# A change to a kernel

A Trainium2 kernel in raw Bass. Each change is traced through the code before it is run; then its result is given, and at the end why.

## The inputs

From the reference program:

~~~python
D_MODEL = 1024
BATCH = 1
SEQ = 128
DEPTH = 2
DEC_BATCH = 1
DEC_SEQ = 512
PAST_LEN = 128
GRID_W = 64
D_MIX = D_MODEL
D_ATTN = D_MIX // 2
D_CONV = D_MIX - D_ATTN
N_HEADS = 4
HEAD_DIM = D_ATTN // (2 * N_HEADS)
V_DIM = 2 * HEAD_DIM
CONV_W = 3
D_FF = 2816
ROPE_BASE = 10000.0
EPS = 1e-6
Q_BLOCK = 128
N_MOD = 6
D_IN = 3 * D_ATTN + 3 * D_CONV
SPLITS = (D_ATTN, 2 * D_ATTN, 3 * D_ATTN, 3 * D_ATTN + D_CONV, 3 * D_ATTN + 2 * D_CONV)
kernel_name = 'hybrid_diffattn_shortconv_dit_step'
_drawn_inputs = setup_inputs
def setup_inputs(seed: int = 0) -> dict:
    key = jax.random.key(seed)
    ks = jax.random.split(key, 24)
    f32 = jnp.float32
    nrm = lambda k, shape, s: jax.random.normal(k, shape, f32) * s
    return {
        'x_prompt': nrm(ks[0], (BATCH, SEQ, D_MODEL), 1.0),
        'x_sample': nrm(ks[1], (DEC_BATCH, DEC_SEQ, D_MODEL), 1.0),
        'cache_k': nrm(ks[2], (DEC_BATCH, DEPTH, PAST_LEN, N_HEADS, 2, HEAD_DIM), 1.0),
        'cache_v': nrm(ks[3], (DEC_BATCH, DEPTH, PAST_LEN, N_HEADS, V_DIM), 1.0),
        'c': nrm(ks[4], (DEC_BATCH, D_MODEL), 1.0),
        'c_ctx': nrm(ks[5], (D_MODEL,), 1.0),
        'w_mod': nrm(ks[6], (DEPTH, D_MODEL, N_MOD * D_MODEL), D_MODEL ** -0.5),
        'b_mod': nrm(ks[7], (DEPTH, N_MOD * D_MODEL), 0.02),
        'norm1_g': 1.0 + nrm(ks[8], (DEPTH, D_MODEL), 0.02),
        'w_in': nrm(ks[9], (DEPTH, D_MODEL, D_IN), D_MODEL ** -0.5),
        'q_norm_g': 1.0 + nrm(ks[10], (DEPTH, HEAD_DIM), 0.02),
        'k_norm_g': 1.0 + nrm(ks[11], (DEPTH, HEAD_DIM), 0.02),
        'lambda_q1': nrm(ks[12], (DEPTH, HEAD_DIM), 0.1),
        'lambda_k1': nrm(ks[13], (DEPTH, HEAD_DIM), 0.1),
        'lambda_q2': nrm(ks[14], (DEPTH, HEAD_DIM), 0.1),
        'lambda_k2': nrm(ks[15], (DEPTH, HEAD_DIM), 0.1),
        'subln_g': 1.0 + nrm(ks[16], (DEPTH, V_DIM), 0.02),
        'conv_w': nrm(ks[17], (DEPTH, CONV_W, D_CONV), CONV_W ** -0.5),
        'conv_norm_g': 1.0 + nrm(ks[18], (DEPTH, D_CONV), 0.02),
        'w_out': nrm(ks[19], (DEPTH, D_MIX, D_MODEL), D_MIX ** -0.5),
        'norm2_g': 1.0 + nrm(ks[20], (DEPTH, D_MODEL), 0.02),
        'w_up': nrm(ks[21], (DEPTH, D_MODEL, 2 * D_FF), D_MODEL ** -0.5),
        'ffn_conv_w': nrm(ks[22], (DEPTH, CONV_W, 2 * D_FF), CONV_W ** -0.5),
        'w_down': nrm(ks[23], (DEPTH, D_FF, D_MODEL), D_FF ** -0.5),
    }
def setup_inputs(seed=0):
    import zlib
    import numpy as np
    out = dict(_drawn_inputs(seed))
    spreads = {}
    factors = {'norm1_g': 2.932,
     'q_norm_g': 8.0,
     'lambda_q1': 3.171,
     'lambda_q2': 4.166,
     'lambda_k2': 5.615,
     'subln_g': 6.35,
     'conv_norm_g': 5.401,
     'norm2_g': 3.163}
    for name, (base, spread) in spreads.items():
        noise = np.random.default_rng([zlib.crc32(name.encode()), seed]).standard_normal(out[name].shape)
        drawn = base * np.exp(spread * noise) if base else spread * noise
        out[name] = __import__('jax').numpy.asarray(drawn.astype(out[name].dtype))
    for name, factor in factors.items():
        out[name] = (out[name] * factor).astype(out[name].dtype)
    return out
~~~

## The kernel

This version passes the check below. Parts that the changes do not touch are left out, as marked.

~~~python
import math
from contextlib import ExitStack
import concourse.bass as bass
import numpy as np
from concourse import mybir
F32 = mybir.dt.float32
F32R = mybir.dt.float32r
ALU = mybir.AluOpType
ACT = mybir.ActivationFunctionType
AX = mybir.AxisListType
ds = bass.ds
P = 128
D = 1024
KT = D // P
DEPTH = 2
SEQ, DEC, PAST = 128, 512, 128
NH, HD, VD = 4, 64, 128
D_ATTN = D_CONV = 512
FF = 2816
NMOD = 6
GRID_W = 64
EPS = 1e-6
SCALE = HD ** -0.5
T = 644
HALF = T // 2
C_PROMPT, C_SAMPLE = 1, 130
TOK_TILES = [C_PROMPT] + [C_SAMPLE + P * i for i in range(DEC // P)]
NT = len(TOK_TILES)
PIECES = [(C_PROMPT, SEQ, 0, C_PROMPT, 0), (C_SAMPLE, HALF - C_SAMPLE, 0, C_SAMPLE, 1),
          (HALF, C_SAMPLE + DEC - HALF, 1, 0, 1)]
TILE_CUTS = [(t, max(c0, h * HALF) - c0, min(c0 + P, (h + 1) * HALF) - max(c0, h * HALF), h, max(c0 - h * HALF, 0))
             for t, c0 in enumerate(TOK_TILES) for h in range(2) if max(c0, h * HALF) < min(c0 + P, (h + 1) * HALF)]
B_RMS = [(5, 6), (5, 6), (3, 4)]
B_SUM, C_SUM = 6, 400
N_KEY = PAST + DEC
TILE_SEQ = [0] + [1] * (DEC // P)
K_PROMPT, K_PAST, K_SAMPLE = 0, SEQ, SEQ + PAST
UC = 256
SLOT = KT * UC
QC, KH = 512, KT // 2
# ... lines 41 to 51 left out
BLK = KH * P
DW = 2 * P
MOD_PRE = 8
MOD_LAYER = 24
MOD_RING = MOD_LAYER - 8
# ... lines 57 to 63 stand in the diff
LAST = DEPTH - 1
GAP_A = [10] * LAST + [6]
def load_order(l):
    mod = [("mod", j) for j in range(MOD_LAYER)]
    split = [("split", n) for n in range(N_SPLIT)]
# ... lines 69 to 77 left out
ORDER = [load_order(l) for l in range(DEPTH)]
# ... lines 79 to 115 left out
V_BMOD, V_N1, V_N2, V_CONV, V_CNG, V_SUB, V_FFN = 0, 48, 56, 64, 76, 80, 128
# ... lines 117 to 119 left out
HALVES = 24
N_SMALL = 15
YT_BANKS = [6, 7, 0, 1, 3, 4, 2, 5, 6, 7]
YT_WAITS = {0: 4, 2: 6, 4: 7, NT: KT}
# ... lines 124 to 136 stand in the diff
    return 2 if h == GAP_A[l] + 1 else MOD_BANK
LAM_INIT = [0.8 - 0.6 * math.exp(-0.3 * i) for i in range(DEPTH)]
def hybrid_step(nc, x_prompt, x_sample, cache_k, cache_v, c_sample, c_ctx, w_mod, b_mod, norm1_g, w_in, q_norm_g,
                k_norm_g, lambda_q1, lambda_k1, lambda_q2, lambda_k2, subln_g, conv_w, conv_norm_g, w_out,
                norm2_g, w_up, ffn_conv_w, w_down, ident_in, rope_in, y_prompt, y_sample, new_k, new_v):
    ctx = ExitStack()
    with ctx:
        def sb(name, shape, dt=F32, scope=None):
            return (scope or ctx).enter_context(nc.sbuf_tensor(name, shape, dt))
        def sem(name):
            return ctx.enter_context(nc.semaphore(name))
        x = sb("x", [P, KT, T])
        raw_all = sb("raw_all", [P, 9 * BLK])
        early = ExitStack()
        pre_w = sb("pre_w", [P, MOD_PRE // 2, SLOT], scope=early)
# ... lines 152 to 158 left out
        tmp = sb("tmp", [P, 2, T])
        ident = sb("ident", [P, P])
        ones = sb("ones", [P, P])
        junk = sb("junk", [P, VD])
        rope = sb("rope", [P, 2, 4, HD])
        vecs = sb("vecs", [P, DEPTH, V_N])
        modv = sb("modv", [P, NMOD, KT, 2])
        gain = sb("gain", [P, KT, 2])
        cT = sb("cT", [P, KT, QUAD])
        mod_row = sb("mod_row", [P, 2 * UC])
        qkg = sb("qkg", [P, 2, DEPTH, HD])
        neglam = sb("neglam", [P, DEPTH])
        lam_s = sb("lam_s", [P, 4])
# ... lines 172 to 180 left out
        brow = sb("brow", [1, 768], scope=early)
        lamb = sb("lamb", [P, 4, DEPTH, HD], scope=early)
        lamp = sb("lamp", [P, 2, DEPTH, HD], scope=early)
        xsq = sb("xsq", [P, NT, D], scope=early)
        early.close()
        mix = ExitStack()
        h_hi = sb("h_hi", [P, KT, T], F32R, scope=mix)
        h_lo = sb("h_lo", [P, KT, T], F32R, scope=mix)
        first = ExitStack()
        mod_q = sb("mod_q", [P, 4, SLOT], scope=first)
        first.close()
        aT = sb("aT", [P, N_KEY], scope=mix)
        rope_q = sb("rope_q", [P, 2, 2, 4, HD], scope=mix)
        qT = sb("qT", [P, NH, NT * P], scope=mix)
        kT = sb("kT", [P, NH, K_SAMPLE + DEC], scope=mix)
        v = sb("v", [P, 6, D_ATTN], scope=mix)
# ... lines 197 to 202 stand in the diff
        rt = sb("rt", [P, 2, D_ATTN], scope=prep)
        kc = sb("kc", [P, D_ATTN], scope=prep)
        prep.close()
        stage = ExitStack()
        xin = sb("xin", [P, NT, D], scope=stage)
        stage.close()
        att = ExitStack()
        probs = sb("probs", [P, 2, 2, N_KEY], scope=att)
        o = sb("o", [P, ROUNDS, VD], scope=att)
        att.close()
        mix.close()
        mlp = ExitStack()
        hc_hi = sb("hc_hi", [P, KH, 4, HALF], F32R, scope=mlp)
        hc_lo = sb("hc_lo", [P, KH, 4, HALF], F32R, scope=mlp)
        early_gap = ExitStack()
# ... lines 218 to 223 left out
        gap.close()
        ub = sb("ub", [P, 2, T], scope=mlp)
        cen = tmp
        gt = sb("gt", [P, T], scope=mlp)
# ... lines 228 to 230 left out
        ub_held = sb("ub_held", [P, 2, T], scope=mlp)
        plain = ExitStack()
        g_early = sb("g_early", [P, 2, 2, T], scope=plain)
        hfull = sb("hfull", [P, KT, T], scope=plain)
        plain.close()
        gg = sb("gg", [P, CHUNKS[0], 2, T], F32R, scope=mlp)
        mlp.close()
# ... lines 238 to 244 stand in the diff
        raw_f = raw_all[:, :]
        raw_b = raw_all[:, :].rearrange("p (b n) -> p b n", n=BLK)
        whi_f, wlo_f = (t[:, :, :].rearrange("p b n -> p (b n)") for t in (w_hi, w_lo))
        whi_b, wlo_b = (t.rearrange("p (b n) -> p b n", n=BLK) for t in (whi_f, wlo_f))
        hb_hi, hb_lo = (t[:, :, :, :].rearrange("p k s n -> p k (s n)") for t in (hc_hi, hc_lo))
        hfv = hfull[:, :, :].rearrange("p k (h n) -> p k h n", h=2)
        mf = modv[:, :, :, :].rearrange("p v t s -> p (v t s)")
        raw_full = [sem("raw_full0"), sem("raw_full1")]
        pre_full = [sem("pre_full%d" % u) for u in range(MOD_PRE)]
        hi_done = [sem("hi_done0"), sem("hi_done1")]
        split_full = [sem("split_full0"), sem("split_full1")]
        unit_done = [sem("unit_done0"), sem("unit_done1")]
        mod_used = sem("mod_used")
        row_read, modT_full, mod_ready = sem("row_read"), sem("modT_full"), sem("mod_ready")
# ... lines 259 to 262 left out
        const_ready, silu_c, setup_full, setup_read = (sem("const_ready"), sem("silu_c"), sem("setup_full"),
                                                       sem("setup_read"))
        lam_ready, lam_exp, cT_ready = sem("lam_ready"), sem("lam_exp"), sem("cT_ready")
# ... lines 266 to 269 left out
        diag_ready, rb_full = sem("diag_ready"), sem("rb_full")
        tmp_ready, hh_ready, h_ready = sem("tmp_ready"), sem("hh_ready"), sem("h_ready")
        qkv_full, qkv_read, qsq_ready, qsum_ready, qrms_ready, qk_ready, qkT_full, qkT_read, v_ready = (
            sem(s) for s in ("qkv_full", "qkv_read", "qsq_ready", "qsum_ready", "qrms_ready", "qk_ready",
# ... lines 274 to 303 left out
        def usable(l, n):
            return l * SPLIT_SLOT + n // 2 + 2
# ... lines 306 to 316 left out
        def _(sp):
# ... lines 318 to 341 left out
            for l in range(DEPTH):
# ... lines 343 to 346 left out
                def split_unit(n):
                    if n < C_U + 6:
                        if n < C_U:
                            load(n % 2, w_in_v, l * KT + n % 2 * KH, KH, n // 2 * QC, QC)
                        else:
                            pair, kind = divmod(n - C_U, 3)
                            col = 3 * D_ATTN + D_CONV * (1, 2, 0)[kind] + pair * UC
# ... lines 354 to 449 left out
                def down_block(c, q):
# ... lines 451 to 459 left out
                    k0 = l * (FF // P) + CH0[c]
# ... lines 461 to 481 left out
        def _(pool):
# ... lines 483 to 486 left out
            for l in range(DEPTH):
# ... lines 488 to 493 left out
                pool.wait_ge(mod_used, MOD_LAYER * l + MOD_PRE + 4)
# ... lines 495 to 499 left out
                def add_block(dst, src, which):
                    pool.dma_start(raw_f[:, BLK * dst:BLK * (dst + 1)], raw_f[:, BLK * src:BLK * (src + 1)],
                                   accum_op=ALU.add).then_inc(sum_full[which], 16)
# ... lines 503 to 520 left out
            pool.wait_ge(out_done, 16 * DEPTH)
            pool.wait_ge(nk_out, 16 * DEPTH)
# ... lines 523 to 531 left out
        def _(pe):
            mm = nc.tensor.matmul
            def gemm(out, b, kt, width, col, mov_hi, mov_lo):
                wh = w_hi[:, b, 0:kt * width].rearrange("p (t n) -> p t n", n=width)
                wl = w_lo[:, b, 0:kt * width].rearrange("p (t n) -> p t n", n=width)
                for k in range(kt):
                    mm(out, wh[:, k, col:col + P], mov_hi(k), start=k == 0, stop=False)
                    mm(out, wh[:, k, col:col + P], mov_lo(k), start=False, stop=False)
                    ins = mm(out, wl[:, k, col:col + P], mov_hi(k), start=False, stop=k == kt - 1)
                return ins
            def mod_sum(l, h, u, b, landed_at):
                if b == "x" or b == "t":
                    pe.wait_ge(modx_full if b == "x" else modt_full, 32 * (l + 1))
                    wu = (mod_x if b == "x" else mod_t)[:, u, :].rearrange("p (t n) -> p t n", n=UC)
                    if b == "t" and u == 0:
                        pe.wait_ge(mod_ready, MOD_LAYER_G * l + h + MOD_PRE_G)
                elif b == "q":
                    pe.wait_ge(modq_full[2 * h + u], 16 * (l + 1))
                    wu = mod_q[:, 2 * h + u, :].rearrange("p (t n) -> p t n", n=UC)
# ... lines 551 to 557 stand in the diff
                else:
                    pe.wait_ge(raw_full[b], landed_at)
                    wu = raw[:, b, :].rearrange("p (t n) -> p t n", n=UC)
                    if u == 0:
                        pe.wait_ge(mod_ready, MOD_LAYER_G * l + h + MOD_PRE_G)
                for part in range(2):
                    for q in range(4):
                        k = 4 * part + q
                        ins = mm(ps[QUAD * q:QUAD * (q + 1), mod_bank(l, h), u * UC:(u + 1) * UC], cT[:, k, :],
                                 wu[:, k, :], start=part == 0, stop=part == 1)
                ins.then_inc(mod_used, 1)
            def mod_turn(l, h):
                if l is None:
                    pe.wait_ge(row_read, PRE_ORDER.index(h) + 1)
                else:
                    pe.wait_ge(row_read, MOD_LAYER_G * l + h + (MOD_PRE_G + 1))
                for t in range(4):
                    ins = nc.tensor.transpose(ps[:, mod_bank(l, h), t * P:(t + 1) * P],
                                              mod_row[:, t * P:(t + 1) * P], ident[:, :])
                ins.then_inc(modT_full, 1)
            def stat(l, which):
                pe.wait_ge(ssq_ready, 3 * l + (1 + which))
                for last, part in enumerate((ssq, sq)):
                    if last and which != 1:
                        pe.wait_ge(sq_ready, 16 * l + KT * (1 + which // 2))
                    for t in range(NT):
                        c0 = C_SUM + NT * last + t
# ... lines 585 to 587 left out
            def spread(l, which):
                for t, off, n, h, p0 in TILE_CUTS:
                    if off == 0:
                        pe.wait_ge(diag_ready, 3 * NT * l + (NT * which + t + 1))
                    ins = mm(ps[:, B_RMS[which][h], p0:p0 + n], ones[:, :], diag[:, t * P + off:t * P + off + n],
                             start=True, stop=True)
                    if off + n == P:
                        ins.then_inc(rb_full, 1)
            pe.sem_inc(unit_done[0], 1)
            pe.sem_inc(unit_done[1], 1)
            pe.sem_inc(stat_full, 1)
            def pre_sum(h):
                for u in range(2):
                    mod_sum(None, h, u, None, None)
# ... lines 602 to 612 left out
            nc.tensor.transpose(ps[:, 7, 0:P], crow[:, :], ident[:, :]).then_inc(setup_full, 1)
            pe.wait_ge(x_in, 32)
            for j in range(2):
                for t in range(4):
                    ins = nc.tensor.transpose(ps[:, j, t * P:(t + 1) * P],
# ... lines 618 to 624 stand in the diff
            pe.wait_ge(ffn_in, 64)
            pe.wait_ge(xT_read, 2 + KT)
            for l in range(DEPTH):
                for r in range(3):
# ... lines 629 to 658 stand in the diff
                        mod_turn(l, h - 1)
                    elif t % 2:
                        r = mod_raw(l, 2 * h + u)
                        mod_sum(l, h, u, r % 2, landed(l, r))
# ... lines 663 to 689 stand in the diff
                ins.then_inc(qkT_full, 1)
                for p in range(1, 3):
                    pe.wait_ge(split_full[0], l * SPLIT_SLOT + 2 + p)
                    for t in range(NT):
                        pe.wait_ge(qkv_read, 2 * NT * l + NT * p + (t + 1 - NT))
                        qkv_unit(0, t)
# ... lines 696 to 703 left out
                    pe.wait_ge(split_full[1], l * SPLIT_SLOT + 2 + p)
# ... lines 705 to 707 left out
                def conv_half(i):
                    n = C_U + i // 4
                    b, tile, h = n % 2, (i % 4) // 2, i % 2
                    if i % 4 == 0:
                        pe.wait_ge(split_full[b], usable(l, n))
# ... lines 713 to 721 left out
                    ins.then_inc(unit_done[b] if i % 4 == 3 else conv_full, 1)
                def qk_scores(i):
# ... lines 724 to 728 left out
                    for s in range(2):
                        if t == 0:
                            parts, k0 = [(0, SEQ)], K_PROMPT
                        else:
                            parts, k0 = ([(512, N_KEY), (0, 512)], [(384, N_KEY), (0, 384)])[s], K_PAST
# ... lines 734 to 784 left out
                def out_unit(n, b):
                    def chain(j, h, k0=0, k1=KT):
                        wh, wl = (half[:, b, :].rearrange("p (t n) -> p t n", n=UC)[:, :, j * P:(j + 1) * P]
# ... lines 788 to 849 left out
                def gate_tile(g, k):
                    wh, wl = (half[:, g, :].rearrange("p (s t n) -> p s t n", s=2, n=P) for half in (w_hi, w_lo))
# ... lines 852 to 871 left out
                def product(b, part, bank, first):
                    out = ps[:, bank, 0:HALF]
                    hh, hl, slot = (hc_hi, hc_lo, part) if part < T1 else (ht_hi, ht_lo, part - T1)
                    for k in range(KH):
                        c0 = BLK * b + P * k
# ... lines 877 to 921 left out
                def down(c, m, k0, k1):
                    kf, b = CHUNKS[c], m // 2 % 2
                    wh, wl = (half[:, b, 0:kf * DW].rearrange("p (t n) -> p t n", n=DW)[
# ... lines 925 to 961 left out
            for j in range(2 * NT):
                kh, t = divmod(j, NT)
                if j in YT_WAITS:
                    pe.wait_ge(x_ready, 16 * DEPTH + YT_WAITS[j])
# ... lines 966 to 972 left out
        def _(act):
            A = nc.scalar.activation
            def rows(l, h):
                if l is None:
                    n = PRE_ORDER.index(h)
                    act.wait_ge(mod_used, 2 * n + 2)
                    if n:
                        act.wait_ge(modT_full, n)
                else:
                    act.wait_ge(mod_used, MOD_LAYER * l + (MOD_PRE + 2 * h + 2))
                A(mod_row[:, :], ps[:, mod_bank(l, h), :], ACT.Copy).then_inc(row_read, 1)
# ... lines 984 to 1005 left out
            A(crow[:, :], crow[:, :], ACT.Silu).then_inc(silu_c, 1)
            act.sem_inc(sq_ready, KT)
            act.wait_ge(x_in, 32)
            for t in range(NT):
                ins = A(xsq[:, t, :], xin[:, t, :], ACT.Square, accum_out=rms5[:, t:t + 1])
            ins.then_inc(sum_ready, 1)
            def rms_of(l, which, scale):
                act.wait_ge(sum_ready, 3 * l + (1 + which))
                A(rms5[:, :], rms5[:, :], ACT.Sqrt, bias=eps[:, :], scale=scale).then_inc(rms_ready, 1)
            rms_of(0, 0, 1.0 / D)
            def split_hi_of(l, n, i=None, size=SLOT):
                b = n % 2
                act.wait_ge(raw_full[b], at(landed(l, raw_of(l, n)), i, 32))
                act.wait_ge(unit_done[b], at(l * SPLIT_SLOT + (n // 2 + 1), i))
                if l and n < 2:
                    act.wait_ge(dn_done, dm(l - 1, len(CHUNKS) - 1, 5 + 2 * n) + 1)
# ... lines 1022 to 1052 stand in the diff
                        dst = kT[:, :, K_PAST:K_PAST + P]
                    elif n <= NT:
                        dst = qT[:, :, (n - 1) * P:n * P]
                    else:
                        t = n - 1 - NT
                        c0 = K_PROMPT if t == 0 else K_SAMPLE + (t - 1) * P
                        dst = kT[:, :, c0:c0 + P]
                    act.wait_ge(qkT_full, 11 * l + (n + 1))
                    A(dst, ps[:, bank, :].rearrange("p (s n) -> p s n", n=P), ACT.Copy).then_inc(qkT_read, 1)
                def item(p, t):
                    if t < NT - 1:
                        act.wait_ge(qkv_full, 12 * l + (4 * p + t + 1))
                    else:
                        act.wait_ge(unit_done[1], done(l, 2 * p + 1))
                    n = NT * p + t
                    A(sq[:, 0:D_ATTN], ps[:, t, :], ACT.Square).then_inc(qsq_ready, 1)
                    if n >= 2:
                        act.wait_ge(qk_ready, 2 * NT * l + (n - 1))
                    A(qraw[:, n % 2, :], ps[:, t, :], ACT.Copy).then_inc(qkv_read, 1)
                    act.wait_ge(qsum_ready, 2 * NT * l + (n + 1))
                    A(st8[:, n % 2, :], st8[:, n % 2, :], ACT.Sqrt, bias=eps[:, :], scale=1.0 / HD
# ... lines 1074 to 1076 left out
                for p in range(3):
                    if p == 1:
                        qk_copy(0)
                    for t in range(NT):
                        if t == NT - 1 and p:
# ... lines 1082 to 1102 stand in the diff
                        else:
                            act.wait_ge(unit_done[1], done(l, 2 * p + 1))
                        A(v[:, t + (t > 0), :], ps[:, t, :], ACT.Copy).then_inc(v_ready, 1)
                for i in range(HALVES):
                    unit, tile, h = i // 4, (i % 4) // 2, i % 2
                    if i % 4 == 0 and unit:
                        split_hi(C_U + unit + 1)
                    if unit % 3 == 0:
                        if i == 12:
                            act.wait_ge(xb_read, 16 * l + 8)
                        if i % 4 == 3:
                            act.wait_ge(unit_done[unit % 2], done(l, C_U + unit))
                        else:
                            act.wait_ge(conv_full, 18 * l + (3 * unit + i % 4 + 1))
                        A(cgb[:, tile, h * HALF:(h + 1) * HALF], ps[:, h, 0:HALF], ACT.Copy).then_inc(cg_read, 1)
                    if 1 <= i < ROUNDS + 1:
                        w = P if (i - 1) % NT == 0 else N_KEY
                        act.wait_ge(aT_full, ROUNDS * l + i)
                        A(aT[:, 0:w], probsT[:, 0:w], ACT.Copy).then_inc(aT_ready, 1)
                    if i < ROUNDS:
# ... lines 1123 to 1127 left out
                        for s in range(2):
                            ins = A(probs[:, i % 2, s, 0:w], scores[:, s * N_KEY:s * N_KEY + w], ACT.Exp,
                                    bias=nbias[:, i % 2, s:s + 1], scale=SCALE,
                                    accum_out=sums[:, i % 2, s:s + 1])
                        ins.then_inc(exp_done, 1)
                    if 2 <= i < ROUNDS + 2:
# ... lines 1134 to 1138 left out
                        if r == ROUNDS - 1:
                            act.drain()
                            A(ssq_o[:, :], ssq_o[:, :], ACT.Sqrt, bias=eps[:, :], scale=1.0 / VD
                              ).then_inc(orms_ready, 1)
                for t in range(NT):
                    c0 = TOK_TILES[t]
# ... lines 1145 to 1150 left out
                for h in range(2):
                    for k in range(4):
                        act.wait_ge(tmp_ready, NORMED * l + (NORM1 + 4 * h + k + 1))
# ... lines 1154 to 1156 left out
                        ins.then_inc(hh_ready, 1)
# ... lines 1158 to 1172 left out
                def h_full(k):
                    act.wait_ge(xr_ready, KT * l + k + 1)
                    for c0, n, s in ((C_PROMPT, SEQ, 0), (C_SAMPLE, DEC, 1)):
                        ins = A(hfull[:, k, c0:c0 + n], hfull[:, k, c0:c0 + n], ACT.Identity,
                                bias=modv[:, 3, k, s:s + 1], scale=gain[:, k, s:s + 1])
# ... lines 1178 to 1344 left out
        def _(dve):
            V = nc.vector
            def mod_post(l, h):
                dve.wait_ge(modT_full, PRE_ORDER.index(h) + 1 if l is None else MOD_LAYER_G * l + (MOD_PRE_G + h + 1))
                vec = h // 2 if l is None else (h // 2 + 2) % NMOD
                c0 = vec * KT + 4 * (h % 2)
                if l is None:
                    bias = vecs[:, 0, V_BMOD + c0:V_BMOD + c0 + 4]
                elif h < 8:
                    bias = vecs[:, l, V_BMOD + c0:V_BMOD + c0 + 4]
                else:
                    bias = vecs[:, l + 1, V_BMOD + c0:V_BMOD + c0 + 4]
                half = modv[:, vec, 4 * (h % 2):4 * (h % 2) + 4, :]
                V.tensor_reduce(half, ps[:, mod_bank(l, h), :].rearrange("p (t q m) -> p t m q", q=4, m=QUAD)[
                    :, :, 0:2, :], axis=AX.X, op=ALU.add)
                dve.drain()
                V.tensor_tensor(half, half, bias.unsqueeze(2).broadcast_to([P, 4, 2]), ALU.add
                                ).then_inc(mod_ready, 1)
            V.memset(crow[:, :], 0.0)
            dve.drain()
# ... lines 1365 to 1369 left out
            dve.drain()
            dve.sem_inc(const_ready, 1)
            for b in range(2):
                dve.sem_inc(split_full[b], 1)
# ... lines 1374 to 1377 left out
            dve.wait_ge(setup_full, 1)
            V.tensor_copy(cT[:, :, 0:2].rearrange("p t s -> p s t"),
                          ps[:, 7, 0:2 * KT].rearrange("p (s t) -> p s t", s=2)).then_inc(setup_read, 1)
            dve.drain()
# ... lines 1382 to 1386 left out
            for k in range(KT):
                dve.wait_ge(xT_full, k + 3)
                V.tensor_copy(x[:, k, C_SAMPLE:C_SAMPLE + DEC], ps[:, (2 + k) % 5, :]).then_inc(xT_read, 1)
            def reciprocals_of(l, which):
                if l or which:
                    dve.wait_ge(stat_full, 3 * l + (1 + which))
                    V.tensor_reduce(rms5[:, :], ps[:, B_SUM, C_SUM:C_SUM + 2 * NT].rearrange(
                        "p (a t) -> p t a", a=2), axis=AX.X, op=ALU.add).then_inc(sum_ready, 1)
                dve.wait_ge(rms_ready, 3 * l + (1 + which))
                V.reciprocal(rms5[:, :], rms5[:, :])
                dve.drain()
                for t in range(NT):
                    V.tensor_scalar(diag[:, t * P:(t + 1) * P], ident[:, :], rms5[:, t:t + 1], None, ALU.mult
                                    ).then_inc(diag_ready, 1)
            reciprocals_of(0, 0)
            def split_lo_of(l, n, i=None, size=SLOT):
                b = n % 2
                dve.wait_ge(hi_done[b], at(l * SPLIT_SLOT + (n // 2 + 1), i))
                V.tensor_tensor(w_lo[:, b, 0:size], raw[:, b, 0:size], w_hi[:, b, 0:size].bitcast(F32),
                                ALU.subtract).then_inc(split_full[b], 1)
            for l in range(DEPTH):
                dve.wait_ge(setup_full, 2 + l)
                V.tensor_copy(vecs[:, l, :], ps[:, 2 + l, 0:V_N]).then_inc(setup_read, 1)
# ... lines 1410 to 1428 stand in the diff
                    split_lo_of(l, n, i, size)
                def gains(vec, gain_col, k0=0, k1=KT):
                    V.scalar_tensor_tensor(out=gain[:, k0:k1, :], in0=modv[:, vec + 1, k0:k1, :], scalar=1.0,
                                           in1=vecs[:, l, gain_col + k0:gain_col + k1].unsqueeze(2).broadcast_to(
# ... lines 1433 to 1465 stand in the diff
                        V.memset(buf[:, :, a:e].bitcast(F32), 0.0)
                dve.drain()
                if l:
                    gains(0, V_N1)
# ... lines 1470 to 1502 stand in the diff
                    dve.wait_ge(qsq_ready, 2 * NT * l + (n + 1))
                    V.tensor_reduce(st8[:, n % 2, :], groups(sq[:, 0:D_ATTN]), axis=AX.X, op=ALU.add
                                    ).then_inc(qsum_ready, 1)
                for p in range(3):
                    if p:
                        split_lo(2 * p + 2)
                        mod_post(l, 2 * p)
# ... lines 1510 to 1521 stand in the diff
                        dve.wait_ge(qrms_ready, 2 * NT * l + (n + 1))
                        V.reciprocal(st8[:, n % 2, :], st8[:, n % 2, :])
                        dve.drain()
                        V.tensor_tensor(groups(q), groups(q),
                                        st8[:, n % 2, :].unsqueeze(2).broadcast_to([P, 8, HD]), ALU.mult)
                        dve.drain()
                        if t < NT - 1:
                            group_sums(n + 1)
                        if t == 0:
                            V.tensor_tensor(groups(qn[:, 0, :]), groups(q),
                                            qkg[:, p, l, :].unsqueeze(1).broadcast_to([P, 8, HD]), ALU.mult
                                            ).then_inc(qk_ready, 1)
                            continue
                        V.tensor_tensor(groups(rt[:, 0, :]), groups(q),
                                        rope_q[:, p, 0, t - 1, :].unsqueeze(1).broadcast_to([P, 8, HD]), ALU.mult)
                        for m in range(2):
                            def member(ap, m):
                                return ap.rearrange("p (a m n) -> p a m n", m=2, n=16)[:, :, m, :]
# ... lines 1540 to 1542 left out
                        dve.drain()
                        V.tensor_tensor(qn[:, t, :], rt[:, 0, :], rt[:, 1, :], ALU.add).then_inc(qk_ready, 1)
# ... lines 1545 to 1547 left out
                for i in range(HALVES):
                    unit, tile, h = i // 4, (i % 4) // 2, i % 2
                    pair, kind = divmod(unit, 3)
                    if 1 <= i < ROUNDS + 1:
# ... lines 1552 to 1555 left out
                        dve.drain()
                        V.tensor_tensor(rec[:, r, 1:2], rec[:, r, 1:2], neglam[:, l:l + 1], ALU.mult)
                        V.tensor_scalar(probs[:, r, 0, 0:w], probs[:, r, 0, 0:w], rec[:, r, 0:1], None, ALU.mult)
                        dve.drain()
                        V.scalar_tensor_tensor(out=probs[:, r, 0, 0:w], in0=probs[:, r, 1, 0:w],
                                               scalar=rec[:, r, 1:2], in1=probs[:, r, 0, 0:w], op0=ALU.mult,
                                               op1=ALU.add).then_inc(a_ready, 1)
                    if i == ROUNDS + 2:
                        dve.wait_ge(orms_ready, l + 1)
                        V.reciprocal(ssq_o[:, :], ssq_o[:, :])
                        dve.drain()
                        V.tensor_tensor(o[:, :, :], o[:, :, :],
                                        ssq_o[:, :].unsqueeze(2).broadcast_to([P, ROUNDS, VD]),
                                        ALU.mult).then_inc(on_ready, 1)
                    if kind:
                        if i % 4 == 3:
                            dve.wait_ge(unit_done[unit % 2], done(l, C_U + unit))
# ... lines 1573 to 1576 left out
                    if kind == 1:
                        dve.wait_ge(cg_read, 8 * l + (4 * pair + i % 4 + 1))
                        V.tensor_tensor(z[:, cols], ps[:, h, 0:HALF], z[:, cols], ALU.mult).then_inc(xb_read, 1)
# ... lines 1580 to 1617 left out
                for t in range(NT):
                    c0 = TOK_TILES[t]
# ... lines 1620 to 1854 left out
def _tables():
    half = HD // 2
# ... lines 1857 to 1885 left out
~~~

## The check

Each version is built for the chip and then run in the instruction-level simulator with its race detector on. The run must end, and the outputs must be finite and agree with the reference within bounds. A version can fail by a data race, a semaphore race, a deadlock, NaN or inf, wrong values, a read of memory that it has not written, or a refusal by the build. The simulator fills memory that was never written with NaN and refuses most reads of bytes that still belong to an earlier tile.

## Change 1, to the kernel above

~~~diff
--- before.py
+++ after.py
@@ -57,7 +57,7 @@
 RAW_SLOT = (N_SPLIT + MOD_RING) // 2
 RAW_PRE = 0
 MOD_PRE_G, MOD_LAYER_G = MOD_PRE // 2, MOD_LAYER // 2
-NORM1, MIXN = NT * KT, 2 * 4
+NORM1, MIXN = 2 * KT, 2 * 4
 NORMED = NORM1 + MIXN
 LAG = 3
 QUAD = 32
@@ -124,13 +124,8 @@
 OT_BANKS = [2, 3, 4, 0, 1]
 MOD_BANK = 7
 PRE_ORDER = [0, 2, 1, 3]
-PRE_BANKS = {0: 0, 2: 1, 1: 7, 3: 7}
+PRE_BANKS = {0: 7, 2: 1, 1: 7, 3: 7}
 PRE_SLOT = {0: 0, 1: 2, 4: 1, 5: 3, 2: 4, 3: 5, 6: 6, 7: 7}
-def norm_order(l):
-    if l == 0:
-        return [(t, 4 * half + k) for half in range(2) for t in range(NT) for k in range(4)]
-    return [(t, k) for t in range(NT) for k in range(KT)]
-NORM_ORDER = [norm_order(l) for l in range(DEPTH)]
 def mod_bank(l, h):
     if l is None:
         return PRE_BANKS[h]
@@ -197,6 +192,9 @@
         cgb = sb("cgb", [P, 2, T], scope=mix)
         tap = tmp
         y = sb("y", [P, 4, T], scope=mix)
+        norm = ExitStack()
+        hn = sb("hn", [P, 4, T], scope=norm)
+        norm.close()
         prep = ExitStack()
         qraw = sb("qraw", [P, 2, D_ATTN], scope=prep)
         qn = sb("qn", [P, NT, D_ATTN], scope=prep)
@@ -238,7 +236,6 @@
         ps = ctx.enter_context(nc.psum_tensor("ps", [P, 8, 512], F32))
         scores = ps[:, 2:5, :].rearrange("p b n -> p (b n)")
         probsT = ps[:, 5:7, :].rearrange("p b n -> p (b n)")
-        tmp_t = tmp[:, :, :].rearrange("p a n -> p (a n)")[:, 0:KT * P].rearrange("p (k n) -> p k n", n=P)
         tmp_h = tmp[:, :, :].rearrange("p a (b n) -> p (a b) n", n=HALF)
         xf = x[:, :, :].rearrange("p t n -> p (t n)")
         raw = raw_all[:, 0:2 * SLOT].rearrange("p (b n) -> p b n", b=2)
@@ -551,7 +548,9 @@
                     if u == 0:
                         pe.wait_ge(mod_ready, MOD_LAYER_G * l + h + MOD_PRE_G)
                 elif l is None:
-                    if h == 3 and u == 0:
+                    if h == 1 and u == 0:
+                        pe.wait_ge(mod_ready, 1)
+                    elif h == 3 and u == 0:
                         pe.wait_ge(mod_ready, 3)
                     pe.wait_ge(pre_full[2 * h + u], 32)
                     wu = pre_unit(2 * h + u).rearrange("p (t n) -> p t n", n=UC)
@@ -618,7 +617,6 @@
                                               xin[:, 0, (4 * j + t) * P:(4 * j + t + 1) * P], ident[:, :])
                 ins.then_inc(xT_full, 1)
             x_sample(range(0, KT))
-            spread(0, 0)
             pe.wait_ge(cT_ready, 1)
             pre_sum(0)
             pe.wait_ge(small_in, 16 * N_SMALL)
@@ -629,30 +627,32 @@
                     ins = nc.tensor.transpose(ps[:, 2 + l, r * P:(r + 1) * P], vrow[:, l, r, :], ident[:, :])
                 ins.then_inc(setup_full, 1)
             mm(ps[:, 4, 0:256], ones[0:1, :], brow[0:1, 512:768], start=True, stop=True)
-            mm(ps[:, 7, :], ones[0:1, :], brow[0:1, 0:512], start=True, stop=True).then_inc(setup_full, 1)
+            mm(ps[:, 0, :], ones[0:1, :], brow[0:1, 0:512], start=True, stop=True).then_inc(setup_full, 1)
             mod_turn(None, 0)
+            spread(0, 0)
             pre_sum(2)
             mod_turn(None, 2)
+            pre_sum(1)
             for l in range(DEPTH):
                 if l:
                     stat(l, 0)
                     spread(l, 0)
-                def qkv_unit(b, t, follow=False):
-                    col = TOK_TILES[t]
+                def qkv_step(b, t, i):
+                    col, k = TOK_TILES[t], b * KH + i
                     wh = w_hi[:, b, :].rearrange("p (t n) -> p t n", n=QC)
                     wl = w_lo[:, b, :].rearrange("p (t n) -> p t n", n=QC)
-                    out = ps[:, t, :]
+                    mm(ps[:, t, :], h_hi[:, k, col:col + P], wh[:, i, :], start=k == 0, stop=False)
+                    mm(ps[:, t, :], h_hi[:, k, col:col + P], wl[:, i, :], start=False, stop=False)
+                    return mm(ps[:, t, :], h_lo[:, k, col:col + P], wh[:, i, :], start=False, stop=k == KT - 1)
+                def qkv_unit(b, t):
                     for i in range(KH):
-                        k = b * KH + i
-                        if follow:
-                            pe.wait_ge(h_ready, NORM1 * l + NORM_ORDER[l].index((t, k)) + 1)
-                        mm(out, h_hi[:, k, col:col + P], wh[:, i, :], start=k == 0, stop=False)
-                        mm(out, h_hi[:, k, col:col + P], wl[:, i, :], start=False, stop=False)
-                        ins = mm(out, h_lo[:, k, col:col + P], wh[:, i, :], start=False, stop=k == KT - 1)
+                        ins = qkv_step(b, t, i)
                     if t == NT - 1:
                         ins.then_inc(unit_done[b], 1)
                     elif b:
                         ins.then_inc(qkv_full, 1)
+                def normed(k, t):
+                    pe.wait_ge(h_ready, NORM1 * l + 2 * k + (2 if t else 1))
                 def pair_steps(h, b, t):
                     u = t // 2
                     if t == 0:
@@ -663,27 +663,35 @@
                 def first_pair_sum(h):
                     for u in range(2):
                         mod_sum(l, h, u, "q", None)
-                def beside_first(b, t):
-                    if l == 0:
-                        if (b, t) in ((0, 0), (0, 2)):
-                            pre_sum(1 + t)
-                        elif (b, t) in ((0, 1), (0, 3)):
-                            mod_turn(None, t)
-                    if (b, t) == ((1, 0) if l else (1, 1)):
+                pe.wait_ge(split_full[0], usable(l, 0))
+                for k in range(KH):
+                    for t in range(NT):
+                        normed(k, t)
+                        ins = qkv_step(0, t, k)
+                    if k == KH - 1:
+                        ins.then_inc(unit_done[0], 1)
+                    if l == 0 and k == 1:
+                        pre_sum(3)
+                    elif l == 0 and k < 3:
+                        mod_turn(None, 1 + k)
+                    elif l and k == 1:
                         first_pair_sum(0)
-                    elif (b, t) == ((0, 2) if l else (1, 2)):
+                    elif l and k == 3:
                         mod_turn(l, 0)
-                    elif (b, t) == ((0, 3) if l else (1, 3)):
-                        first_pair_sum(1)
+                pe.wait_ge(split_full[1], usable(l, 1))
+                for k in range(KH, KT):
+                    for t in range(3):
+                        normed(k, t)
+                        ins = qkv_step(1, t, k - KH)
+                        if k == KT - 1:
+                            ins.then_inc(qkv_full, 1)
                 if l == 0:
-                    first_units = [(b, t) for b in range(2) for t in range(NT)]
-                else:
-                    first_units = [(0, 0), (1, 0), (0, 1), (1, 1), (0, 2), (0, 3), (0, 4), (1, 2), (1, 3), (1, 4)]
-                for b, t in first_units:
-                    if t == 0:
-                        pe.wait_ge(split_full[b], usable(l, b))
-                    qkv_unit(b, t, follow=True)
-                    beside_first(b, t)
+                    first_pair_sum(0)
+                qkv_unit(1, 3)
+                if l == 0:
+                    mod_turn(l, 0)
+                qkv_unit(1, 4)
+                first_pair_sum(1)
                 pe.wait_ge(kv_in, 16 * l + 16)
                 for s in range(4):
                     ins = nc.tensor.transpose(ps[:, 5, s * P:(s + 1) * P], kc[:, s * P:(s + 1) * P], ident[:, :])
@@ -1022,31 +1030,33 @@
                 A(w_hi[:, b, 0:size], raw[:, b, 0:size], ACT.Copy).then_inc(hi_done[b], 1)
             rows(None, 0)
             split_hi_of(0, 0)
-            act.wait_ge(lam_ready, 1)
-            A(lam_s[:, :], lam_s[:, :], ACT.Exp).then_inc(lam_exp, 1)
             rows(None, 2)
             for l in range(DEPTH):
                 def split_hi(n, i=None, size=SLOT):
                     split_hi_of(l, n, i, size)
                 def rms(which, scale):
                     rms_of(l, which, scale)
-                def norm_hi(i):
-                    t, k = NORM_ORDER[l][i]
-                    act.wait_ge(tmp_ready, NORMED * l + (i + 1))
-                    A(h_hi[:, k, TOK_TILES[t]:TOK_TILES[t] + P], tmp_t[:, i % KT, :], ACT.Identity,
-                      bias=modv[:, 0, k, TILE_SEQ[t]:TILE_SEQ[t] + 1]).then_inc(hh_ready, 1)
+                def norm_hi(k):
+                    for s, (c0, n) in enumerate(((C_PROMPT, SEQ), (C_SAMPLE, DEC))):
+                        act.wait_ge(tmp_ready, NORMED * l + 2 * k + s + 1)
+                        A(h_hi[:, k, c0:c0 + n], hn[:, k % 4, c0:c0 + n], ACT.Identity,
+                          bias=modv[:, 0, k, s:s + 1]).then_inc(hh_ready, 1)
                 if l:
                     rms(0, 1.0 / D)
                     split_hi(1)
-                for i in range(NORM1):
-                    if l == 0 and i == NORM1 // 2:
+                for k in range(KT):
+                    norm_hi(k)
+                    if l == 0 and k == 0:
+                        rows(None, 1)
+                    elif l == 0 and k == 3:
                         act.wait_ge(mod_used, 4)
                         split_hi(1)
-                    norm_hi(i)
-                    if l == 0 and i in (11, 19):
-                        rows(None, 1 if i == 11 else 3)
-                    if l and i == 27:
+                        rows(None, 3)
+                        act.wait_ge(lam_ready, 1)
+                        A(lam_s[:, :], lam_s[:, :], ACT.Exp).then_inc(lam_exp, 1)
+                    elif l and k == 5:
                         rows(l, 0)
+                split_hi(2)
                 def qk_copy(n):
                     bank = 5 if n == 0 else 5 + (n - 1) % NT % 2
                     if n == 0:
@@ -1082,21 +1092,19 @@
                             rows(l, 2 * p)
                         if p:
                             qk_copy(1 + (p - 1) * NT + t)
-                    split_hi(2 * p + 2)
-                    if p == 0:
-                        if l == 0:
-                            rows(l, 0)
-                        else:
-                            rows(l, 1)
+                    if p:
+                        split_hi(2 * p + 2)
+                    elif l == 0:
+                        rows(l, 0)
                     for t in range(2 if p == 0 else 0, NT):
                         if t == NT - 1 and p:
                             rows(l, 2 * p + 1)
-                        if t == min(3 + p, NT - 1):
+                        if t == NT - 1 and p == 0:
+                            rows(l, 1)
+                        if t == NT - 1:
                             split_hi(2 * p + 3)
                         if p < 2:
                             item(p, t)
-                            if l == 0 and p == 0 and t == 3:
-                                rows(l, 1)
                             continue
                         if t < NT - 1:
                             act.wait_ge(qkv_full, 12 * l + (4 * p + t + 1))
@@ -1410,19 +1418,13 @@
             dve.wait_ge(setup_full, 4)
             V.tensor_copy(qkg[:, :, :, :].rearrange("p a l n -> p (a l n)"), ps[:, 4, 0:256]
                           ).then_inc(setup_read, 1)
-            V.tensor_copy(lamb[:, :, :, :].rearrange("p a l n -> p (a l n)"), ps[:, 7, :]).then_inc(setup_read, 1)
+            V.tensor_copy(lamb[:, :, :, :].rearrange("p a l n -> p (a l n)"), ps[:, 0, :]).then_inc(setup_read, 1)
             dve.drain()
             mod_post(None, 0)
             split_lo_of(0, 0)
             for l in range(DEPTH):
                 V.tensor_scalar(vecs[:, l, V_SUB:V_SUB + 1], vecs[:, l, V_SUB:V_SUB + 1], 1.0 - LAM_INIT[l], None,
                                 ALU.mult)
-            lv = lamb[:, :, :, :].rearrange("p (a c) l n -> p a c (l n)", c=2)
-            V.tensor_tensor(lamp[:, :, :, :].rearrange("p a l n -> p a (l n)"), lv[:, :, 0, :], lv[:, :, 1, :],
-                            ALU.mult)
-            dve.drain()
-            V.tensor_reduce(lam_s[:, :], lamp[:, :, :, :].rearrange("p a l n -> p (a l) n"), axis=AX.X, op=ALU.add
-                            ).then_inc(lam_ready, 1)
             mod_post(None, 2)
             for l in range(DEPTH):
                 def split_lo(n, i=None, size=SLOT):
@@ -1433,33 +1435,26 @@
                                                [P, k1 - k0, 2]), op0=ALU.add, op1=ALU.mult)
                 def reciprocals(which):
                     reciprocals_of(l, which)
-                def norm_items(i0, i1, beside):
-                    def segments(t):
-                        return [(TOK_TILES[t] + off, n, off, h, p0) for tile, off, n, h, p0 in TILE_CUTS if tile == t]
-                    for i in range(i0, i1 + LAG):
-                        if i < i1:
-                            t, k = NORM_ORDER[l][i]
-                            dve.wait_ge(rb_full, 3 * NT * l + (2 if t < 2 else 4) + 1)
-                            if i >= KT:
-                                dve.wait_ge(h_ready, NORM1 * l + (i - KT + 1))
-                            for c, m, p0, h, ph in segments(t):
+                def norm_tiles(k0, k1):
+                    dve.wait_ge(rb_full, 3 * NT * l + NT)
+                    for i in range(k0, k1 + 2):
+                        if i < k1:
+                            if i >= 4:
+                                dve.wait_ge(h_ready, NORM1 * l + 2 * (i - 3))
+                            for c0, n, h, p0, s in PIECES:
                                 ins = V.scalar_tensor_tensor(
-                                    out=tmp_t[:, i % KT, p0:p0 + m], in0=x[:, k, c:c + m],
-                                    scalar=gain[:, k, TILE_SEQ[t]:TILE_SEQ[t] + 1],
-                                    in1=ps[:, B_RMS[0][h], ph:ph + m], op0=ALU.mult, op1=ALU.mult)
-                            ins.then_inc(tmp_ready, 1)
-                        if i >= i0 + LAG:
-                            j = i - LAG
-                            t, k = NORM_ORDER[l][j]
-                            dve.wait_ge(hh_ready, NORMED * l + (j + 1))
-                            for c, m, p0, h, ph in segments(t):
-                                ins = V.scalar_tensor_tensor(
-                                    out=h_lo[:, k, c:c + m], in0=tmp_t[:, j % KT, p0:p0 + m],
-                                    scalar=modv[:, 0, k, TILE_SEQ[t]:TILE_SEQ[t] + 1],
-                                    in1=h_hi[:, k, c:c + m].bitcast(F32), op0=ALU.add, op1=ALU.subtract)
-                            ins.then_inc(h_ready, 1)
-                            if j in beside:
-                                beside[j]()
+                                    out=hn[:, i % 4, c0:c0 + n], in0=x[:, i, c0:c0 + n], scalar=gain[:, i, s:s + 1],
+                                    in1=ps[:, B_RMS[0][h], p0:p0 + n], op0=ALU.mult, op1=ALU.mult)
+                                if c0 != C_SAMPLE:
+                                    ins.then_inc(tmp_ready, 1)
+                        if i >= k0 + 2:
+                            k = i - 2
+                            for s, (c0, n) in enumerate(((C_PROMPT, SEQ), (C_SAMPLE, DEC))):
+                                dve.wait_ge(hh_ready, NORMED * l + 2 * k + s + 1)
+                                V.scalar_tensor_tensor(
+                                    out=h_lo[:, k, c0:c0 + n], in0=hn[:, k % 4, c0:c0 + n],
+                                    scalar=modv[:, 0, k, s:s + 1], in1=h_hi[:, k, c0:c0 + n].bitcast(F32),
+                                    op0=ALU.add, op1=ALU.subtract).then_inc(h_ready, 1)
                     dve.drain()
                 for buf in (h_hi, h_lo):
                     for a, e in ((0, 1), (C_SAMPLE - 1, C_SAMPLE), (T - 2, T)):
@@ -1470,33 +1465,43 @@
                     dve.drain()
                     reciprocals(0)
                     split_lo(1)
-                    norm_items(0, NORM1, {27: lambda: mod_post(l, 0)})
+                    norm_tiles(0, KT)
+                    mod_post(l, 0)
                 else:
                     gains(0, V_N1, 0, 4)
                     dve.drain()
-                    norm_items(0, NORM1 // 2, {15: lambda: mod_post(None, 1)})
+                    norm_tiles(0, 4)
+                    lv = lamb[:, :, :, :].rearrange("p (a c) l n -> p a c (l n)", c=2)
+                    V.tensor_tensor(lamp[:, :, :, :].rearrange("p a l n -> p a (l n)"), lv[:, :, 0, :], lv[:, :, 1, :],
+                                    ALU.mult)
+                    dve.drain()
+                    V.tensor_reduce(lam_s[:, :], lamp[:, :, :, :].rearrange("p a l n -> p (a l) n"), axis=AX.X,
+                                    op=ALU.add).then_inc(lam_ready, 1)
+                    mod_post(None, 1)
+                    split_lo(1)
+                    mod_post(None, 3)
+                    dve.drain()
+                    gains(0, V_N1, 4, KT)
+                    dve.drain()
+                    norm_tiles(4, KT)
                     dve.wait_ge(lam_exp, 1)
                     V.tensor_tensor(neglam[:, :], lam_s[:, DEPTH:2 * DEPTH], lam_s[:, 0:DEPTH], ALU.subtract)
                     dve.drain()
                     for j in range(DEPTH):
                         V.tensor_scalar(neglam[:, j:j + 1], neglam[:, j:j + 1], -LAM_INIT[j], None, ALU.add)
-                    split_lo(1)
-                    mod_post(None, 3)
-                    dve.drain()
-                    gains(0, V_N1, 4, KT)
-                    dve.drain()
-                    norm_items(NORM1 // 2, NORM1, {})
-                dve.wait_ge(mod_used, MOD_LAYER * l + MOD_PRE + 1)
-                for a in range(2):
-                    g4 = qkg[:, a, l, :].unsqueeze(1).broadcast_to([P, 4, HD])
-                    V.tensor_tensor(rope_q[:, a, 0, :, :], rope[:, 0, :, :], g4, ALU.mult)
-                    for m in range(2):
-                        def member(ap, m):
-                            return ap.rearrange("p (a m n) -> p a m n", m=2, n=16)[:, :, m, :]
-                        V.tensor_tensor(member(rope_q[:, a, 1, :, :].rearrange("p t n -> p (t n)"), m),
-                                        member(rope[:, 1, :, :].rearrange("p t n -> p (t n)"), m),
-                                        g4.rearrange("p t (a m n) -> p t a m n", m=2, n=16)[:, :, :, 1 - m, :],
-                                        ALU.mult)
+                split_lo(2)
+                def rope_tables():
+                    dve.wait_ge(mod_used, MOD_LAYER * l + MOD_PRE + 1)
+                    for a in range(2):
+                        g4 = qkg[:, a, l, :].unsqueeze(1).broadcast_to([P, 4, HD])
+                        V.tensor_tensor(rope_q[:, a, 0, :, :], rope[:, 0, :, :], g4, ALU.mult)
+                        for m in range(2):
+                            def member(ap, m):
+                                return ap.rearrange("p (a m n) -> p a m n", m=2, n=16)[:, :, m, :]
+                            V.tensor_tensor(member(rope_q[:, a, 1, :, :].rearrange("p t n -> p (t n)"), m),
+                                            member(rope[:, 1, :, :].rearrange("p t n -> p (t n)"), m),
+                                            g4.rearrange("p t (a m n) -> p t a m n", m=2, n=16)[:, :, :, 1 - m, :],
+                                            ALU.mult)
                 def groups(ap):
                     return ap.rearrange("p (g n) -> p g n", n=HD)
                 def group_sums(n):
@@ -1510,12 +1515,12 @@
                     for t in range(NT if p < 2 else 0):
                         n = NT * p + t
                         if t == 1 and p == 0:
-                            split_lo(2)
-                            if l == 0:
-                                mod_post(l, 0)
-                        if t == 3 + p:
+                            rope_tables()
+                        if t == 2 and p == 0 and l == 0:
+                            mod_post(l, 0)
+                        if t == NT - 1:
+                            split_lo(2 * p + 3)
                             mod_post(l, 2 * p + 1)
-                            split_lo(2 * p + 3)
                         q = qraw[:, n % 2, :]
                         if t == 0:
                             group_sums(n)
~~~

### Trace

1. The hunks in order.
- `NORM1` goes from NT*KT = 40 to 2*KT = 16, so `NORMED` = 24.
- `PRE_BANKS[0]` goes from 0 to 7; `NORM_ORDER` is removed.
- `hn` [P,4,T] is a new SBUF tensor in its own scope, closed before `prep`; `tmp_t` is removed.
- PE: `mod_sum(None,1,0)` gains a wait `mod_ready >= 1`. `spread(0,0)` moves after `mod_turn(None,0)`. The lamb broadcast matmul moves from bank 7 to bank 0. `pre_sum(1)` moves ahead of the layer loop.
- PE first QKV: k-outer order, `normed(k,t)` waits on `h_ready`.
- ACT: `norm_hi(k)` does two pieces per k; `rows`, `split_hi` and the lambda Exp are reordered.
- DVE: lamb is read from bank 0; the lambda product moves after `norm_tiles(0,4)`; `norm_tiles`, `split_lo(2)` and `rope_tables` are re-placed.

2. Normalisation counts. DVE, for i, walks PIECES: c0 = 1 (inc), c0 = 130 (none), c0 = 0 of half 1. The tuple is `(C_SAMPLE, HALF-C_SAMPLE, 0, C_SAMPLE, 1)` = (130,192,0,130,1), and the third is (322,320,1,0,1). The two increments per k are on pieces 1 and 3. ACT waits 2k+1 and 2k+2, then covers columns 1..128 and 130..641. The third piece's increment follows the second on the same queue, and the Trainium skill calls the Vector queue strict FIFO with a drain between instructions. `hh_ready` and `h_ready` each rise by two per k. `h_ready` base is 16l; `tmp_ready` base is 24l, where later uses `NORMED*l + NORM1 + 4h+k+1` add 8. These agree.

3. `hn` reuse: at i = 4, DVE waits `h_ready >= 2*(4-3)` = 2, both pieces of k = 0 finished, so slot 0 is free; ACT read it before `hh_ready`. At i = 7, 8 is needed, k = 3 done. In the loop from k0 = 4, i = 4 and 5 write before the lagging k = 4 item, and all of k = 0..3 ran in `norm_tiles(0,4)`. For i = 6, k = 4 needs `hh_ready` 9, from ACT `norm_hi(4)`. No stall arises in this loop by itself.

4. Does `hn` share bytes with live data? It opens after `y` and closes before `prep`, so `hn` occupies bytes of `qraw` and `qn`, later of `xin`, `probs`, `o`. `hn` is 4*644*4 = 10304 bytes. `qraw` 2*512*4 = 4096, `qn` 5*512*4 = 10240. So `hn` overlays `qraw` and the first 6208 bytes of `qn`.
ACT writes `qraw` only after `qkv_full`, which follows the PE's k = 7 matmuls and hence `h_ready` for k = 7; DVE's last read of `hn` precedes that increment. For tile 0 that wait is only `normed(7,0)` = 16l+15, but the loop runs t = 0,1,2 and `qkv_full` for tile 0 is attached to `qkv_step(1,0,3)`. At that time DVE may still be reading `hn[:,3,130:642]` for k = 7, s = 1. Slot 3 starts at 3*2576 = 7728 bytes; that is beyond `qraw` (0..4095) and inside `qn` at 3632. Does anything write `qn` early? `qn` tile 0 spans 4096..6143, written by DVE itself, after its own loop and drain. ACT's `qraw` write at n = 0,1 touches bytes 0..4095, slots 0 and 1 (0..5151), last used for k = 4 and 5. Those finished before `h_ready` 15. That closes.

5. `hn` against `xin` in layer 0. `xin` [P,NT,D] begins where `prep` begins, thus also at the `hn` bytes. DVE writes `hn` at layer 0 after `rb_full >= 5`. PE's `spread(0,0)` follows the x transposes on the PE queue, and matmuls complete in program order. ACT's Square reads of `xin` end in `sum_ready`, which leads to `rms_ready`, `reciprocals_of(0,0)` and `diag_ready`, which `spread` waits on. Ordered. `kc` sits beyond `hn` if `rt` does: 4096+10240 = 14336, so the cache load into `kc` does not meet `hn`.
In layer 1 the bytes last held `gg` of layer 0; its ending readers are the down matmuls, before `stat(1,0)` on the PE queue, and the `rb_full` wait orders DVE after them. Within layer 0 `early` tensors end near `xsq`; `hn` position relative to these was formerly held by `qraw` only after more work. The early scope overlays from the `mix` start: `pre_w` 4*2048*4 = 32768, plus left-out tensors, `brow`, `lamb`, `lamp`, `xsq` (20480).

6. Where is `hn` in the overlay? From the `mix` start: `h_hi` and `h_lo` are 8*644*4 = 20608 each, 41216; `aT` 2560; `rope_q` 2*2*256*4 = 4096; `qT` 4*640*4 = 10240; `kT` 4*768*4 = 12288; `v` 12288; then `cgb` 5152, `y` 10304. `hn` lies past 98000. The early area has `pre_w` 32768 and `xsq` 20480, `lamb` 2048, `lamp` 1024, `brow` 3072, with some left-out tensors that cannot be summed. However `early` also contains `pre_unit` data, which may start elsewhere. Question: does the moved lambda product at layer 0 now read `lamb` after `h_hi` and `h_lo` have been written over it? `h_hi`/`h_lo` take the first 41216 bytes of the overlay; `pre_w` takes the first 32768. Lines 172 to 180 hold the other early tensors; `lamb` lies after them.

7. Test the early overlay. In the old code `pre_sum(1)` and `pre_sum(3)` already read pre units while h was being written, so units 2, 3, 6, 7 lie away from writes or in the other buffer. `PRE_SLOT` puts unit 0 to slot 0, 1 to 2, 4 to 1, 5 to 3, and 2,3,6,7 to slots 4..7. `pre_w` has four slots, so 0..3 are h = 0 and h = 2 (units 0,1,4,5). Slots 4..7 are elsewhere, by a left-out line. `pre_sum(0)` and `pre_sum(2)` finish before DVE's `mod_post(None,2)`, which precedes `h_hi` writes. Safe. For `lamb` and `lamp` the old product ran before the zeroing; now it runs with `h_hi/h_lo` k = 0..3 written in full: `h_hi` bytes 0..10303, `h_lo` 20608..30911. Both are inside `pre_w`'s 32768. The edge memsets, though, cover `buf[:, :, a:e]` at all eight k: `h_lo` k = 7 is at 20608+7*2576 = 38640..41215, with columns 0, 129, 642, 643 cleared. Early tensors after `pre_w` at 32768..41215 would meet these. `brow` is read by PE before. `lamb` starts at 32768 + left-out early tensors + 3072 = 35840 or more. `vrow` ([P, DEPTH, 3, P] by its use, 3072) and `crow` (512) may be among these; their scope is unseen. `lamb`'s place cannot be fixed.

8. Bank 7 and the sequence of `mod_turn(None,0)`. `PRE_BANKS[0]` = 7: `pre_sum(0)` writes bank 7. Bank 7 earlier holds the crow transpose, read by DVE before `cT_ready`; PE waits `cT_ready` 1. ACT copies bank 7 to `mod_row` after `mod_used` 2; `mod_turn(None,0)` waits `row_read` 1 and transposes into bank 7; DVE `mod_post(None,0)` reads it. `pre_sum(1)` writes bank 7 again with the new wait `mod_ready >= 1`, posted by `mod_post(None,0)`. `pre_sum(3)` waits `mod_ready >= 3`, posted by the third, `mod_post(None,1)`.

9. Bank 0: x sample banks are (2+k)%5, so bank 0 is used at k = 3; `xT_read >= 2+KT` orders the copy before lamb's matmul. DVE copies it with `setup_read`. QKV tile 0 at k = 0 writes bank 0 after `h_ready` 1, after DVE's copy on its queue and `dve.drain()`. Closed. Spread's banks 5 and 6 (`B_RMS[0]`) are not used by x-sample's banks 0..4 or bank 7; QKV uses banks 0..4. `pre_sum(2)` uses bank 1: QKV tile 1 writes bank 1 after `normed(0,1)`, after `mod_post(None,2)`. Closed.

10. Deadlock walk, layer 0. DVE: `mod_post(None,0)`, `split_lo(0)`, `mod_post(None,2)`, `norm_tiles(0,4)`. ACT: `rows(None,0)`, `split_hi(0)`, `rows(None,2)`, `norm_hi(0)`, `rows(None,1)` (needs `mod_used` 6 from `pre_sum(1)`, already ahead on PE, and `modT_full` 2), `norm_hi(1..3)`. PE: k = 0 steps, `mod_turn(None,1)` needs `row_read` 3, given. k = 1, `pre_sum(3)` needs `mod_ready` 3: DVE's `mod_post(None,1)` after `norm_tiles(0,4)` and the lambda product; that needs `modT_full` 3, given. ACT after `norm_hi(3)`: `split_hi(1)`, then `rows(None,3)` needs `mod_used` 8 and `modT_full` 3. DVE `split_lo(1)` needs `hi_done[1]`; ACT supplies it. PE k = 2: `mod_turn(None,3)` needs `row_read` 4. DVE `mod_post(None,3)` then gains and `norm_tiles(4,KT)`. ACT meanwhile waits `lam_ready`, posted earlier. No cycle.

11. After: ACT `split_hi(2)` needs `unit_done[0]` after first unit, signalled at k = 3, t = 4. DVE `split_lo(2)` needs `hi_done`. PE `split_full[1]` usable. Then ACT item(0,0), item(0,1) need `qkv_full` 1, 2, and `rows(0,0)` needs `first_pair_sum(0)`, which waits `modq_full`. `mod_q` bytes at the h end are loaded after `mod_used` (24l+12 style, pool waits `MOD_LAYER*l + MOD_PRE + 4` for a later load). `first_pair_sum(0)` on PE comes after three tiles. `mod_turn(0,0)` then waits `row_read` 5; ACT's items 0 and 1 need DVE: n = 0 `group_sums`, then t = 1 calls `rope_tables`, waiting `mod_used >= 9`, met by `first_pair_sum(0)`'s first unit. At t = 2 DVE runs `mod_post(0,0)`: needs `mod_turn(0,0)`, after `qkv_unit(1,3)`, after ACT's `rows(0,0)`, which follows item 1. Item 1's `qsum_ready` comes from `group_sums(1)` in DVE's t = 0. Clear.
At t = 4 DVE does `split_lo(3)` before `mod_post(l,1)`; ACT runs `rows(l,1)` then `split_hi(3)` then item 4. `rows(l,1)` needs `first_pair_sum(1)`, whose bank 7 is protected for `q` by the left-out-free `mod_ready` wait? In the "q" branch the visible wait is `if u == 0: pe.wait_ge(mod_ready, MOD_LAYER_G*l + h + MOD_PRE_G)`; h = 1 needs 5, from `mod_post(0,0)` at t = 2. Available before item 4.

12. Layer 1. PE: k = 1 `first_pair_sum(0)`, k = 3 `mod_turn(1,0)` needing `row_read` of ACT `rows(1,0)` after `norm_hi(5)`. DVE's `norm_tiles(0,KT)` runs freely to i = 7, needing only hh values; `norm_hi(5)` needs no PE progress. Then `mod_post(1,0)` follows on DVE. `first_pair_sum(0)`'s bank for (1,0) is 7 unless `GAP_A` matches: `h == GAP_A+1` = 7 in layer 1, so bank 7. Closed. ACT's `split_hi(2)` then waits `unit_done[0]`, posted at k = 3 before `mod_turn`. DVE's `split_lo(2)` follows. `rope_tables` waits `mod_used` 33, already reached, and overwrites `rope_q`, whose bytes `mod_q` may share.

13. `mod_q` against `rope_q`: `mod_q` starts after `h_lo` at 41216 and spans 32768 bytes, covering `aT`, `rope_q`, `qT`, `kT` and part of `v`. `rope_q` is 43776..47871, `mod_q` unit 0 is 41216..49407. `rope_tables` waits `MOD_PRE + 1`, unit 0 consumed: exact. `qT`/`kT` writes come later after `qkT_full`, behind `first_pair_sum(1)` on PE. And the `mod_q` load in layer 0 overlays early bytes 41216 to 73983, while `lamb` is now read later. What gates that load is left out. `xsq` (20480) is in that span too.

14. `lamb` in that span: early order is `pre_w` 32768, left-out ones, `brow`, `lamb`, `lamp`, `xsq`. The edge memsets of step 7 are on DVE itself, before the product, and hurt only if `lamb` starts below 41216. With `crow`, `vrow` and any row buffers in between, `lamb` plausibly starts above that, but this is not printed.

15. ACT's tables and `lam_s`: Exp after `lam_ready`, DVE waits `lam_exp` after `norm_tiles(4,KT)`. `neglam` is then read in attention. Space: `hn` is 10304 bytes and overlaid by `prep` of at least 14336+4096+2048, so no peak grows.

16. Weighing. Counters, banks and the walk close; the riskiest new access is the later read of `lamb`, in bytes whose next owner may be `h_lo` columns or `mod_q`. No printed line shows a failure; the `hn` overlay closes by `diag_ready` and `h_ready`. The forecast is a pass, with the `lamb` placement and its gate as the remaining doubt.

Verdict before the run: it passes the check (chance of passing: 66 in 100).

### Result

The version read memory that it had not written, or went out of bounds.

~~~text
RuntimeError: Attempt to read data for sbuf tensor lamb (id: 37) accessed memory that's potentially conflicting with
  - h_hi (line 140, 
~~~

## Trying a fix

The message says that a read of `lamb` met bytes that may conflict with `h_hi`; it is cut inside `h_hi`'s entry, so no address is shown. The only printed read of `lamb` is the product through `lv`. `lamb` belongs to `early`, closed before `h_hi` is allocated, so its bytes may be reused. The change moved that product behind `norm_tiles(0, 4)`. By then DVE has zeroed the edge columns of `h_hi` and `h_lo` at all eight k, and ACT has written `h_hi` for k = 0 to 3. Step 7 assumed equal starting points for `pre_w` and `h_hi` and weighed only `h_lo`. The repair must consume `lamb` and `lamp` before the memsets. Ahead of `mod_post(None, 2)`, that helper's drain also separates the last `lamp` read from them. No other `lamb` or `lamp` access sits late.

~~~diff
--- before.py
+++ after.py
@@ -1426,4 +1426,10 @@
                 V.tensor_scalar(vecs[:, l, V_SUB:V_SUB + 1], vecs[:, l, V_SUB:V_SUB + 1], 1.0 - LAM_INIT[l], None,
                                 ALU.mult)
+            lv = lamb[:, :, :, :].rearrange("p (a c) l n -> p a c (l n)", c=2)
+            V.tensor_tensor(lamp[:, :, :, :].rearrange("p a l n -> p a (l n)"), lv[:, :, 0, :], lv[:, :, 1, :],
+                            ALU.mult)
+            dve.drain()
+            V.tensor_reduce(lam_s[:, :], lamp[:, :, :, :].rearrange("p a l n -> p (a l) n"), axis=AX.X, op=ALU.add
+                            ).then_inc(lam_ready, 1)
             mod_post(None, 2)
             for l in range(DEPTH):
@@ -1472,10 +1478,4 @@
                     dve.drain()
                     norm_tiles(0, 4)
-                    lv = lamb[:, :, :, :].rearrange("p (a c) l n -> p a c (l n)", c=2)
-                    V.tensor_tensor(lamp[:, :, :, :].rearrange("p a l n -> p a (l n)"), lv[:, :, 0, :], lv[:, :, 1, :],
-                                    ALU.mult)
-                    dve.drain()
-                    V.tensor_reduce(lam_s[:, :], lamp[:, :, :, :].rearrange("p a l n -> p (a l) n"), axis=AX.X,
-                                    op=ALU.add).then_inc(lam_ready, 1)
                     mod_post(None, 1)
                     split_lo(1)
~~~

DVE now reads `lamb` and `lamp` before any write to `h_hi`, `h_lo` or `hn`, so these new owners can no longer meet the product. `lam_ready` still rises once, earlier than ACT's later wait, and no count or space total changes. The Exp and the `neglam` update keep the change's places. The remaining risk is a hidden second fault: `hn` over bytes of pre units 6 and 7, or a left-out gate. A pass is more likely. Chance of passing: 72 in 100.

The patched version passed the check.

The pass confirms that consuming `lamb` and `lamp` before the clears cures the fault; the patched version was not run on a chip. It gives up the product's deferral behind `norm_tiles(0, 4)` and keeps the rest of the change. A later place, after `mod_post(None, 2)` and before the layer loop, looks possible with its own drain, but was not run. "Weighed only `h_lo`" holds for step 7's clears alone: it weighed `h_hi` bytes "0..10303" too.

## Why change 1 failed

The deciding rule is the check's: it refuses most reads of bytes that belong to another tile, the product's read of `lamb` among them. Before the change, DVE's own program order together with its drains protected `lamb`: the product stood ahead of the layer loop, and so ahead of every write to `h_hi` and `h_lo`.

A chip would very likely suffer too (not run): `lamb` is 512 floats per partition, and inside `h_hi` a run of that length misses every cleared column only as exactly 130 to 641. Writing `lamp`, allocated after `lamb`, would also likely overwrite live h values. No semaphore helps, since the program order itself is wrong.

The trace in hindsight. Step 6 raised the right question, but it and step 7 placed the mix scope at the start of `pre_w`, giving `lamb` "35840 or more". The declarations show `tmp`, `ident`, `ones`, `rope`, `vecs` and others, kept in `ctx`, between `pre_w` and `brow`. With those still live, `h_hi` need not start at `pre_w`; a start near the later early group (`brow`, `lamb`, `lamp`, `xsq`) is likely. `brow` is 3072 bytes and `h_hi` 20608, so `lamb` easily falls within `h_hi`.

Step 14 then held that the clears hurt only below 41216 from `pre_w`, and called a safe place plausible. Step 7's claim that the k = 0 to 3 writes stay inside `pre_w` falls with the same layout. Step 16 passed a read moved beyond the first writes of its successor tensors. Step 13's mapping of `mod_q` onto early bytes 41216 to 73983, with `xsq` inside, rests on that layout and falls too. Step 2 has a slip without effect: the third piece has `c0` = 322, and the 0 is its `p0`. The patched version keeps the counters and the bank order of steps 2 and 8 to 12, and its pass agrees with them.

To carry over. When a change moves a read of a tensor from a closed scope later in its queue, and the tensor is not written anew before that read, list, for every tensor allocated after the close, its first writes to the bytes being read, and require the read before them. A tensor such as `xin` may be written earlier if its bytes lie elsewhere. Lay out a scope with the still-open tensors interleaved, not as one contiguous block.
